# A change to a kernel

A Trainium2 kernel in raw Bass. Each change is traced through the code before it is run; then its result is given, and at the end why.

## The inputs

From the reference program:

~~~python
D_MODEL = 1024
BATCH = 1
SEQ = 1024
DEPTH = 1
CHUNK = 64
EPS = 1e-6
SSD_HEADS = 16
SSD_HEAD_DIM = 64
SSD_INNER = SSD_HEADS * SSD_HEAD_DIM
SSD_GROUPS = 4
SSD_HPG = SSD_HEADS // SSD_GROUPS
SSD_STATE = 128
SSD_CONV = 4
SSD_CONV_CH = SSD_INNER + 2 * SSD_GROUPS * SSD_STATE
HG_HEADS = 8
HG_KDIM = 128
HG_VDIM = 128
HG_K = HG_HEADS * HG_KDIM
HG_V = HG_HEADS * HG_VDIM
MIX_WIDTH = SSD_INNER + HG_V
IN_SIZES = (SSD_INNER, SSD_CONV_CH, SSD_HEADS, HG_K, HG_K, HG_V, HG_V)
IN_COLS = SSD_INNER + SSD_CONV_CH + SSD_HEADS + 2 * HG_K + 2 * HG_V
PEER_HEADS = 8
PEER_KEYS = 128
PEER_EXPERTS = PEER_KEYS * PEER_KEYS
PEER_TOPK = 16
PEER_QDIM = 256
PEER_HALF = PEER_QDIM // 2
PEER_BLOCK = 128
kernel_name = "hymba_ssd_hgrn2_peer_block"
_drawn_inputs = setup_inputs
def setup_inputs(seed: int = 0) -> dict:
    key = jax.random.key(seed)
    ks = jax.random.split(key, 20)
    f32 = jnp.float32
    nrm = lambda k, shape, sc: jax.random.normal(k, shape, f32) * sc
    dt0 = jnp.exp(jax.random.uniform(ks[4], (DEPTH, SSD_HEADS), f32, np.log(1e-3), np.log(1e-1)))
    return {
        "x": nrm(ks[0], (BATCH, SEQ, D_MODEL), 1.0),
        "ln_mix_w": 1.0 + nrm(ks[1], (DEPTH, D_MODEL), 0.05),
        "w_in": nrm(ks[2], (DEPTH, D_MODEL, IN_COLS), D_MODEL ** -0.5),
        "conv_w": nrm(ks[3], (DEPTH, SSD_CONV, SSD_CONV_CH), SSD_CONV ** -0.5),
        "conv_b": nrm(ks[5], (DEPTH, SSD_CONV_CH), 0.02),
        "dt_bias": dt0 + jnp.log(-jnp.expm1(-dt0)),
        "a_log": jnp.log(jax.random.uniform(ks[6], (DEPTH, SSD_HEADS), f32, 1.0, 16.0)),
        "d_skip": 1.0 + nrm(ks[7], (DEPTH, SSD_HEADS), 0.1),
        "ssd_norm_w": 1.0 + nrm(ks[8], (DEPTH, SSD_INNER), 0.05),
        "lb_logits": 1.0 + nrm(ks[9], (DEPTH + 1, HG_K), 0.1),
        "hg_norm_w": 1.0 + nrm(ks[10], (DEPTH, HG_V), 0.05),
        "w_out": nrm(ks[11], (DEPTH, MIX_WIDTH, D_MODEL), MIX_WIDTH ** -0.5),
        "ln_ffn_w": 1.0 + nrm(ks[12], (DEPTH, D_MODEL), 0.05),
        "w_query": nrm(ks[13], (DEPTH, D_MODEL, PEER_HEADS * PEER_QDIM), D_MODEL ** -0.5),
        "sub_keys": nrm(ks[14], (DEPTH, PEER_HEADS, 2, PEER_KEYS, PEER_HALF), PEER_HALF ** -0.5),
        "u_table": nrm(ks[15], (DEPTH, PEER_EXPERTS, D_MODEL), D_MODEL ** -0.5),
        "v_table": nrm(ks[16], (DEPTH, PEER_EXPERTS, D_MODEL), 0.5),
        "ln_final_w": 1.0 + nrm(ks[17], (D_MODEL,), 0.05),
    }
def setup_inputs(seed=0):
    import zlib
    import numpy as np
    out = dict(_drawn_inputs(seed))
    spreads = {}
    factors = {'lb_logits': 4.035}
    for name, (base, spread) in spreads.items():
        noise = np.random.default_rng([zlib.crc32(name.encode()), seed]).standard_normal(out[name].shape)
        drawn = base * np.exp(spread * noise) if base else spread * noise
        out[name] = __import__('jax').numpy.asarray(drawn.astype(out[name].dtype))
    for name, factor in factors.items():
        out[name] = (out[name] * factor).astype(out[name].dtype)
    return out
~~~

## The kernel

This version passes the check below. Parts that the changes do not touch are left out, as marked.

~~~python
from contextlib import ExitStack
import concourse.bass as bass
from concourse import mybir
ALU = mybir.AluOpType
ACT = mybir.ActivationFunctionType
AX = mybir.AxisListType
F32 = mybir.dt.float32
U32 = mybir.dt.uint32
P = 128
SEQ, D = 1024, 1024
NB = SEQ // P
KT = D // P
EPS = 1e-6
HALF, HC = SEQ // 2, NB // 2
GROUPS, HPG, HD = 4, 4, 64
XW = HPG * HD
# ... lines 17 to 23 left out
HEADS = 8
HG_COLS = 4 * P
HG_PARTS = [slice(0, P), slice(P, 2 * P), slice(2 * P, HG_COLS)]
HG_PIECES = 2 + NB // 2
HEAD_PARTS = [[0], [1], [2, 3], [4, 5]]
LEVELS = 7
MIX = 2 * D
# ... lines 31 to 36 left out
DB = NB // 2
# ... lines 38 to 40 left out
GE = 8
NG = KEYS // GE
SLOTS = 2 * GE
UT = 3
# ... lines 45 to 47 left out
RING = 5
OB = 3
SELB = 64
MB = DB - 1
PAIR = 2 * DB * P
LOW = -3.0e38
def cols(c):
    return slice(c * P, (c + 1) * P)
# ... lines 56 to 73 left out
def past(count):
    return count + 1
# ... lines 76 to 103 left out
        right = m[:, :, 1, :]
# ... lines 105 to 114 left out
def input_norm(nc, x, ln_w, w_ssd, C, hnT, w_group, group_in):
    with ExitStack() as ctx:
        def sb(name, shape, dt=F32):
            return ctx.enter_context(nc.sbuf_tensor("nrm_" + name, shape, dt))
# ... lines 119 to 127 left out
        ss = sb("ss", [P, NB])
        rs = sb("rs", [P, NB])
        lnw = sb("lnw", [P, KT])
        BANKS = 4
        ps = ctx.enter_context(nc.psum_tensor("nrm_ps", [P, BANKS, 512], F32))
# ... lines 133 to 204 left out
        def sb(name, shape, dt=F32):
            return ctx.enter_context(nc.sbuf_tensor("head_" + name, shape, dt))
# ... lines 207 to 219 left out
        self.gs = [sb("gs0", [P, HC, P])]
        self.gend = sb("gend", [P, NB])
        self.G, self.k, self.q, self.ke, self.qs = [[flat[:, i * HALF:(i + 1) * HALF]] for i in range(5)]
        self.W = [flat[:, 5 * HALF:(5 + LEVELS) * HALF].rearrange("p (j l) -> p j l", j=LEVELS)]
# ... lines 224 to 227 left out
        self.q_ready, self.v_ready, self.g_ready = sem("q_ready"), sem("v_ready"), sem("g_ready")
        self.span, self.decayed, self.weighted = sem("span"), sem("decayed"), sem("weighted")
        self.own_prep = sem("own_prep")
    def second(self, nc, ctx):
        def sb(name, shape):
            return ctx.enter_context(nc.sbuf_tensor("head_" + name, shape, F32))
# ... lines 234 to 239 left out
def heads_act(nc, act, H, n, half, part, raw):
    raw_q, raw_f, raw_g = raw
    G, W = H.G[half], H.W[half]
# ... lines 243 to 248 left out
    elif part in (1, 2):
# ... lines 250 to 258 left out
def heads_dve(nc, dve, prep, H, u, half, part, reset, raw_v):
    n = u * 2 + half
    G, W, k, q, ke, qs = H.G[half], H.W[half], H.k[half], H.q[half], H.ke[half], H.qs[half]
# ... lines 262 to 301 left out
def ssd(nc, w, w_in, w_ssd, par, w_hg, lb_logits, C, hnT, Y, spent, hw, H):
    with ExitStack() as ctx:
        def sb(name, shape, dt=F32):
            return ctx.enter_context(nc.sbuf_tensor("ssd_" + name, shape, dt))
# ... lines 306 to 311 left out
        def psum(name, shape):
            return ctx.enter_context(nc.psum_tensor("ssd_" + name, shape, F32))
# ... lines 314 to 328 left out
        awide = sb("awide", [P, HPG, P])
        natural = sb("natural", [P, 3 * P])
        dec = sb("dec", [P, HPG, P])
        att = sb("att", [P, HPG, P])
# ... lines 333 to 336 left out
        state = sb("state", [P, HPG, HD])
        ps_piece = psum("ps_piece", [P, 2, 512])
        ps_cb = psum("ps_cb", [P, 512])
        ps_turn = psum("ps_turn", [P, 512])
        ps_rows = psum("ps_rows", [P, HPG, P])
        ps_y = psum("ps_y", [P, 2, HPG, HD])
        ps_state = psum("ps_state", [P, 512])
# ... lines 344 to 346 left out
        piece_made, piece_out = sem("piece_made"), sem("piece_out")
# ... lines 348 to 353 left out
        stage_a, natural_out = sem("stage_a"), sem("natural_out")
        diff_ready, dec_ready, att_ready = sem("diff_ready"), sem("dec_ready"), sem("att_ready")
        stage_b, chunk_done, state_ready = sem("stage_b"), sem("chunk_done"), sem("state_ready")
# ... lines 357 to 363 left out
        def _(sp):
# ... lines 365 to 372 left out
            with sp.Fori(1, GROUPS) as u:
                for i, part in enumerate(SSD_PARTS):
                    sp.wait_ge(piece_made, past(u * 2 * SSD_PIECES - (SSD_PIECES - 2 * i - 1 if i < CT else 0)))
                    sp.dma_start(w[:, :, part], w_ssd[bass.ds(u, 1), :, :, part].rearrange("o p k c -> p (o k) c")
# ... lines 377 to 381 left out
        def _(pool):
            nc.gpsimd.memset(raw[:, 0, :, 0:PAD], 0.0).then_inc(padded, 1)
            with pool.Fori(0, GROUPS) as u:
                for c in range(NB):
                    if c % HC == 0:
# ... lines 387 to 393 stand in the diff
            def piece(u, half, p):
                if half == 0 and (p % 2 == 0 or p == 1):
                    pe.wait_ge(w_in[p // 2 if p % 2 == 0 else CT], (u + 1) * 16)
                n = (u * 2 + half) * SSD_PIECES + p
                if not (isinstance(n, int) and n < 2):
                    pe.wait_ge(piece_out, past(n - 1))
                bank = ps_piece[:, p % 2, :]
                for k in range(KT):
                    if p % 2 == 0:
                        i = p // 2
                        mm = nc.tensor.matmul(bank, w[:, k, i * P:(i + 1) * P],
                                              hnT[:, half, k, :],
                                              start=(k == 0), stop=(k == KT - 1))
                    else:
                        mm = nc.tensor.matmul(bank[:, 0:XW + HPG], hnT[:, half, k, cols(p // 2)],
                                              w[:, k, CT * P:SSD_COLS], start=(k == 0), stop=(k == KT - 1))
                mm.then_inc(piece_made, 1)
            def head_piece(half, p):
                pe.wait_ge(head_in, 16 * KT)
                pe.wait_ge(piece_out, past(GROUPS * 2 * SSD_PIECES + half * HG_PIECES + p - 1))
                bank = ps_piece[:, p % 2, :]
                for kt in range(KT):
                    wk = first_weights(Y, kt)
                    if p < 2:
                        mm = nc.tensor.matmul(bank, wk[:, p * P:(p + 1) * P], hnT[:, half, kt, :],
                                              start=(kt == 0), stop=(kt == KT - 1))
                    else:
                        mm = nc.tensor.matmul(bank[:, 0:2 * P], hnT[:, half, kt, cols(p - 2)],
                                              wk[:, 2 * P:4 * P], start=(kt == 0), stop=(kt == KT - 1))
                mm.then_inc(piece_made, 1)
            def sums(n, half):
# ... lines 425 to 428 left out
                nc.tensor.matmul(ps_sum[:, 0:m], C["tri"][:], av, start=True, stop=True)
                nc.tensor.matmul(ps_sum[:, m:2 * m], C["ones"][:], av, start=True, stop=True).then_inc(summed, 1)
            def body(u, last):
                for c in range(NB):
                    half = c // HC
                    if c % HC == 0:
                        pe.wait_ge(activated, past((u * 2 + half + 1) * CT))
                    pe.wait_ge(wide_ready, past(u * NB + c + 1))
                    pe.wait_ge(att_ready, past(u * NB + c))
# ... lines 438 to 446 stand in the diff
                    else:
                        for p in HEAD_PARTS[c % HC]:
                            head_piece(half, p)
                    if c % HC == HC - 2 and not (last and half == 1):
                        sums(u * 2 + half + 1, 1 - half)
                    pe.wait_ge(state_ready, past(u * NB + c + 1))
                    pe.wait_ge(chunk_done, past(u * NB + c))
                    pe.wait_ge(att_ready, past(u * NB + c + 1))
                    nc.tensor.matmul(ps_y[:, 0].rearrange("p r d -> p (r d)"), xc[:, 3, cols(c)],
                                     state[:].rearrange("p r d -> p (r d)"), start=True, stop=True)
                    for r in range(HPG):
                        nc.tensor.matmul(ps_y[:, 1, r, :], att[:, r, :], xdt[:, r, :], start=True, stop=True)
                    nc.tensor.matmul(ps_state[:, 0:XW], natural[:, 2 * P:3 * P],
                                     xdte[:].rearrange("p r d -> p (r d)"), start=True, stop=True).then_inc(stage_b, 1)
            for half in range(2):
                for p in range(SSD_PIECES):
                    piece(0, half, p)
# ... lines 464 to 466 left out
        def _(act):
# ... lines 468 to 470 left out
            def out(u, half, p):
# ... lines 472 to 475 left out
                if p % 2 == 0:
                    nc.scalar.activation(raw[:, half, p // 2, PAD:PAD + HALF], ps_piece[:, p % 2, :],
                                         ACT.Copy).then_inc(piece_out, 1)
                else:
                    nc.scalar.activation(rawz[:, half * HC + p // 2, :], ps_piece[:, p % 2, 0:XW + HPG],
                                         ACT.Copy).then_inc(piece_out, 1)
            def head_out(half, p):
                act.wait_ge(piece_made, past(GROUPS * 2 * SSD_PIECES + half * HG_PIECES + p + 1))
                bank = ps_piece[:, p % 2, 0:HALF if p < 2 else 2 * P]
                nc.scalar.activation(first_piece(Y, half, p), bank, ACT.Copy).then_inc(piece_out, 1)
# ... lines 486 to 505 left out
            def body(u, last):
                for c in range(NB):
                    half = c // HC
                    act.wait_ge(stage_a, past(u * NB + c + 1))
                    act.wait_ge(chunk_done, past(u * NB + c))
                    nc.scalar.activation(natural[:], ps_turn[:, 0:3 * P], ACT.Copy).then_inc(natural_out, 1)
# ... lines 512 to 541 left out
        def _(dve):
# ... lines 543 to 601 left out
            def body(u, last):
                pu = pr[:, bass.ds(u, 1), :].rearrange("p o c -> p (o c)")
                for c in range(NB):
# ... lines 605 to 608 left out
                    if c == 0:
                        dve.wait_ge(stage_b, past(u * NB))
                        nc.vector.memset(state[:], 0.0).then_inc(state_ready, 1)
                    def wide(ap):
                        return ap[:, c, :].unsqueeze(2).to_broadcast([P, HPG, HD])
                    dve.wait_ge(stage_a, past(u * NB + c + 1))
                    dve.wait_ge(stage_b, past(u * NB + c))
# ... lines 616 to 627 left out
                    nc.vector.tensor_tensor(att[:], dec[:], ps_cb[:, 0:P].unsqueeze(1).to_broadcast([P, HPG, P]),
                                            ALU.mult).then_inc(att_ready, 1)
                    if not (last and half == 1):
                        prepare(u + half, 1 - half, c % HC)
                    else:
                        if c % HC == 0:
# ... lines 634 to 637 left out
                            dve.wait_ge(piece_out, past(GROUPS * 2 * SSD_PIECES + HG_PIECES))
                        heads_dve(nc, dve, head_prep, H, 0, 0, c % HC, C["reset"][:, 0:HALF], first_raw(Y, 0)[3])
                    dve.wait_ge(stage_b, past(u * NB + c + 1))
                    own.done(nc.vector.tensor_tensor(state[:], state[:], wide(decay_all), ALU.mult))
                    ins = nc.vector.tensor_tensor(state[:], state[:],
                                                  ps_state[:, 0:XW].rearrange("p (r d) -> p r d", r=HPG), ALU.add)
                    own.done(ins)
                    if c < NB - 1:
                        dve.sem_inc(state_ready, 1)
                    own.done(nc.vector.tensor_tensor(y[:], ps_y[:, 0], wide(from_start), ALU.mult))
                    own.done(nc.vector.tensor_tensor(y[:], y[:], ps_y[:, 1], ALU.add))
                    own.done(nc.vector.tensor_tensor(y[:], y[:], skip[:], ALU.add))
                    own.done(nc.vector.tensor_tensor(
                        Y[:, c, bass.ds(u * XW, XW)], y[:].rearrange("p r d -> p (r d)"), zs[:, c, :], ALU.mult))
# ... lines 652 to 658 left out
def hgrn(nc, w_hg, C, hnT, Y, osq, ysq, sel, sel_zeroed, H):
    with ExitStack() as ctx:
        def sb(name, shape, dt=F32):
            return ctx.enter_context(nc.sbuf_tensor("hg_" + name, shape, dt))
# ... lines 663 to 668 left out
        def psum(name, shape):
            return ctx.enter_context(nc.psum_tensor("hg_" + name, shape, F32))
        H.second(nc, ctx)
        w = H.w
        raw_q = sb("raw_q", [P, SEQ])
        raw_f = sb("raw_f", [P, SEQ])
        raw_vg = sb("raw_vg", [P, NB, 2 * P])
        junk = sb("junk", [P, P])
# ... lines 677 to 688 stand in the diff
        stage_a, stage_b, mask_done = sem("stage_a"), sem("stage_b"), sem("mask_done")
        ken_ready, att_ready, state_ready = sem("ken_ready"), sem("att_ready"), sem("state_ready")
        o_squared, o_gated, kept = sem("o_squared"), sem("o_gated"), sem("kept")
# ... lines 692 to 697 stand in the diff
            with eng.Fori(0, HEADS - 1) as u:
                body(u, False)
            body(HEADS - 1, True)
        @block.sync
        def _(sp):
            prime(sp, primed)
            with sp.Fori(2, HEADS) as u:
                for i, part in enumerate(HG_PARTS):
                    sp.wait_ge(piece_made, past(u * 2 * HG_PIECES - (HG_PIECES - i - 1 if i < 2 else 0)))
                    sp.dma_start(w[:, :, part], w_hg[bass.ds(u, 1), :, :, part].rearrange("o p k c -> p (o k) c")
# ... lines 708 to 713 left out
        def _(pe):
            def piece(u, half, p):
                if half == 0 and p <= 2:
                    pe.wait_ge(H.w_in[p], u * 16)
                n = (u * 2 + half) * HG_PIECES + p
                pe.wait_ge(piece_out, past(n - 1))
                bank = ps_piece[:, p % 2, :]
                for kt in range(KT):
                    if p < 2:
                        mm = nc.tensor.matmul(bank, w[:, kt, p * P:(p + 1) * P],
                                              hnT[:, half, kt, :],
                                              start=(kt == 0), stop=(kt == KT - 1))
                    else:
# ... lines 727 to 757 stand in the diff
        def _(act):
            def first_out(half, p):
                place = (raw_q, raw_f)[p][:, half * HALF:(half + 1) * HALF] if p < 2 else raw_vg[:, half * HC + p - 2, :]
                nc.scalar.activation(place, first_piece(Y, half, p), ACT.Copy).then_inc(piece_out, 1)
            def out(u, half, p):
                n = u * 2 + half
                act.wait_ge(piece_made, past(n * HG_PIECES + p + 1))
                if p < 2:
                    nc.scalar.activation((raw_q, raw_f)[p][:, half * HALF:(half + 1) * HALF], ps_piece[:, p % 2, :],
                                         ACT.Copy).then_inc(piece_out, 1)
                else:
                    if p == 2:
                        act.wait_ge(H.v_ready, past(n - 1))
                    nc.scalar.activation(raw_vg[:, half * HC + p - 2, :], ps_piece[:, p % 2, 0:2 * P],
                                         ACT.Copy).then_inc(piece_out, 1)
            def prepare(n, half, part):
                if part == 3:
                    return
                if part == 0:
# ... lines 777 to 804 stand in the diff
                act.dma_start(sel[:, pairs, 0:P // SELB].rearrange("a i q two t -> a i (q two t)"),
                              zero[:].unsqueeze(1).to_broadcast([P, KEYS // 4, 2 * P])).then_inc(sel_zeroed, 16)
            act.sem_inc(piece_out, HG_PIECES)
            for p in range(HG_PIECES):
# ... lines 809 to 811 left out
        def _(dve):
            prep = Own(dve, H.own_prep, 1)
            nc.vector.memset(masked[:], 0.0).then_inc(cleared, 1)
            dve.wait_ge(cleared, past(1))
            def prepare(u, half, part):
                if part == 0:
# ... lines 818 to 853 stand in the diff
            heads(dve, body)
            dve.wait_ge(kept, past(HEADS))
def need(eng, sem, count):
    if count > 0:
        eng.wait_ge(sem, count)
class Route:
    def __init__(self, nc, ctx):
        def sb(name, shape, dt=F32):
            return ctx.enter_context(nc.sbuf_tensor("route_" + name, shape, dt))
        def sem(name):
            return ctx.enter_context(nc.semaphore("route_" + name))
        self.ut = sb("ut", [P, 2, KT, P])
        self.wk = sb("wk", [P, WK])
        self.xg = sb("xg", [P, KT, 2 * P])
        self.qs = sb("qs", [P, 2, 2 * P])
# ... lines 869 to 882 left out
        flat = self.ut[:].rearrange("p s k c -> p (s k c)")
# ... lines 884 to 960 left out
def mix_out(nc, x, w_out, mix_w, ffn_w, w_route, sel, sel_zeroed, C, Y, osq, ysq, xnT, R):
    with ExitStack() as ctx:
        def sb(name, shape, dt=F32):
            return ctx.enter_context(nc.sbuf_tensor("mo_" + name, shape, dt))
# ... lines 965 to 970 left out
        def psum(name, shape):
            return ctx.enter_context(nc.psum_tensor("mo_" + name, shape, F32))
# ... lines 973 to 976 left out
        ss = sb("ss", [P, NB])
# ... lines 978 to 1057 left out
                        mm = nc.tensor.transpose(bank[:, j, :], Y[:, b, k * P:(k + 1) * P], C["ident"][:])
# ... lines 1059 to 1065 left out
                    mm = nc.tensor.transpose(ps_x[:, j, :], Y[:, b, D + k * P:D + (k + 1) * P], C["ident"][:])
# ... lines 1067 to 1129 left out
        def _(act):
# ... lines 1131 to 1159 left out
            for b in range(NB):
# ... lines 1161 to 1181 left out
                nc.scalar.activation(Y[:, b, D:MIX], Y[:, b, 0:D], ACT.Square,
                                     accum_out=ss[:, b:b + 1]).then_inc(h_squared, 1)
# ... lines 1184 to 1223 left out
        def _(dve):
# ... lines 1225 to 1262 left out
            for b in range(NB):
# ... lines 1264 to 1266 left out
                nc.vector.tensor_tensor(Y[:, b, 0:D], ps_h[:].rearrange("p a c -> p (a c)"), xr,
                                        ALU.add).then_inc(h_ready, 1)
# ... lines 1269 to 1273 left out
                nc.vector.tensor_scalar(ss[:, b:b + 1], ss[:, b:b + 1], 1.0 / D, EPS, ALU.mult,
                                        ALU.add).then_inc(h_meaned, 1)
# ... lines 1276 to 1280 left out
                nc.vector.scalar_tensor_tensor(out=Y[:, b, D:MIX], in0=Y[:, b, 0:D], scalar=rs[:, b:b + 1], in1=fw,
# ... lines 1282 to 1286 left out
def peer(nc, w_route, u_cols, v_cols, u_rows, v_rows, fin_w, sel, C, Y, hnT, R, out):
    with ExitStack() as ctx:
        def sb(name, shape, dt=F32):
            return ctx.enter_context(nc.sbuf_tensor("peer_" + name, shape, dt))
        def sem(name):
            return ctx.enter_context(nc.semaphore("peer_" + name))
        def psum(name, shape):
            return ctx.enter_context(nc.psum_tensor("peer_" + name, shape, F32))
        ur = sb("ur", [P, RING, D])
        vr = sb("vr", [P, RING, D])
        va = sb("va", [P, GE, D // 2])
# ... lines 1298 to 1300 left out
        first_key = sb("first_key", [P, MB * P], U32)
# ... lines 1302 to 1309 left out
        ps_q = psum("ps_q", [P, 2, 2 * P])
        ps_s = psum("ps_s", [P, 2, 2, KEYS])
        ps_t = psum("ps_t", [P, 4, P])
        ps_d = psum("ps_d", [P, 2, 512])
        ps_o = psum("ps_o", [P, OB, 512])
        xT = hnT[:, 0]
        vb = hnT[:, 1]
        ut, wk, qs, xg, picks = [R.ut[:, 0], R.ut[:, 1], ut2[:]], R.wk, R.qs, R.xg, R.picks
        fw = wk[:, 0:D]
        mflat = mt[:].rearrange("p s c -> p (s c)")
        hot_a = [mflat[:, i * 512:(i + 1) * 512].rearrange("p (q c) -> p q c", q=4) for i in range(2)]
        hot_b = [mflat[:, 1024 + i * 512:1024 + (i + 1) * 512].rearrange("p (q c) -> p q c", q=4) for i in range(2)]
# ... lines 1322 to 1328 stand in the diff
            return DB + r // (2 * PH * TOPK) * 2 + r // TOPK % 2
        def ht(e, tb=None):
            s = e % GE
            cut = slice(0, 512) if tb is None else cols(tb)
            return Y[:, s // 2, D + s % 2 * 512:D + (s % 2 + 1) * 512][:, cut]
        def v_tile(e, half):
            return (va[:], vb)[half][:, e % GE, :]
        def m_tile(e):
            return mt[:, e // 2 % 2, :].rearrange("p (q two t) -> p q two t", two=2, t=SELB)[:, :, e % 2, :]
        fw_in = sem("fw_in")
        split_done, pick_turned, pick_out = sem("split_done"), sem("pick_turned"), sem("pick_out")
        hot_a_ready, hot_b_ready, sel_made, staged = sem("hot_a_ready"), sem("hot_b_ready"), sem("sel_made"), sem("staged")
        last_apart, last_ready = sem("last_apart"), sem("last_ready")
        sel_out = [sem(f"sel_out{i}") for i in range(4)]
        x_turned, x_out = sem("x_turned"), sem("x_out")
        u_in, m_in, v_in = ([sem(f"u_in{i}") for i in range(UT)], [sem(f"m_in{i}") for i in range(2)],
# ... lines 1345 to 1354 left out
        M_GROUPS = MB * P // 4
        PER_BATCH = SELB // 4
        HALVES = 2 * MB * P // SELB
# ... lines 1358 to 1360 left out
        def sel_stores(i):
            return 16 * stage_parts(i) * ((HALVES - 1 - i) // 4 + 1)
# ... lines 1363 to 1379 left out
            return 2 if m == 0 else 4
        @block.sync
        def _(sp):
            sp.dma_start(wk[:, 0:WQ], w_route[1, :, 0:WQ]).then_inc(R.wq_in[1], 16)
# ... lines 1384 to 1389 stand in the diff
                for i in range(parts):
                    bs = slice(i * 4 // parts, (i + 1) * 4 // parts)
# ... lines 1392 to 1400 stand in the diff
            for g in range(NG):
                for e in range(g * GE + UT, min((g + 1) * GE + UT, KEYS)):
                    sp.wait_ge(s_made, e - UT + 1)
                    sp.dma_start(ut[e % UT], u_cols[e]).then_inc(u_in[e % UT], 16)
                    if e == (g + 1) * GE - 1:
                        need(sp, o_made, g * GE)
                        sp.dma_start(vb, v_cols[g, 1]).then_inc(v_in[1], 16)
                if g + 1 < NG:
                    sp.wait_ge(o_made, g * GE + GE // 2)
                    sp.dma_start(va[:], v_cols[g + 1, 0]).then_inc(v_in[0], 16)
            sp.wait_ge(written, NB * 16)
        @block.gpsimd
        def _(pool):
            def u_row(r):
                pool.wait_ge(R.routed, DU + r // TOPK + 1)
                need(pool, dot_done, r - RING + 1)
                pool.indirect_dma_start(ur[:, r % RING, :], None, u_rows,
                                        bass.IndirectOffsetOnAxis(ap=index[:, r // TOPK % 4, r % TOPK:r % TOPK + 1], axis=0)
                                        ).then_inc(got_u[r % RING], 16)
            def v_row(r):
                pool.wait_ge(R.routed, DU + r // TOPK + 1)
                need(pool, comb_done, r - RING + 1)
# ... lines 1423 to 1431 stand in the diff
                for r in (2 * p + RING, 2 * p + 1 + RING):
                    if r < ROWS:
                        u_row(r)
# ... lines 1435 to 1438 left out
        def _(pe):
            def query(i):
# ... lines 1441 to 1443 left out
                for p in range(2):
                    for k in range(KT):
                        mm = nc.tensor.matmul(ps_q[:, p, :], wq[:, k, p * P:(p + 1) * P], xg[:, k, :],
                                              start=(k == 0), stop=(k == KT - 1))
                mm.then_inc(R.q_made, 1)
            def score(i):
# ... lines 1450 to 1452 left out
                for j in range(2):
                    for p in range(2):
                        mm = nc.tensor.matmul(ps_s[:, j, p, :], qs[:, p, cols(j)], wkeys[:, p, :],
                                              start=True, stop=True)
                mm.then_inc(R.scores_made, 1)
            def turn_x(r):
                b, part = DB + 2 + r // 2, r % 2
                need(pe, x_out, r)
                pe.wait_ge(pick_out, MB)
                for j in range(4):
                    k = part * 4 + j
                    mm = nc.tensor.transpose(ps_t[:, j, :], Y[:, b, D + k * P:D + (k + 1) * P], C["ident"][:])
                mm.then_inc(x_turned, 1)
            def turn_picks(b):
                pe.wait_ge(split_done, 1)
                need(pe, pick_out, b)
                for i, part in enumerate((D_FIRST, D_SECOND, D_GATE)):
                    mm = nc.tensor.transpose(ps_t[:, i, :], picks[part][:, cols(DB - MB + b)], C["ident"][:])
                mm.then_inc(pick_turned, 1)
            turn_picks(0)
            turn_picks(1)
            for j in range(M_GROUPS):
# ... lines 1475 to 1480 left out
                for q in range(4):
                    mm = nc.tensor.matmul(ps_o[:, j % 2, q * P:(q + 1) * P], hot_a[j % 2][:, q, :], hot_b[j % 2][:, q, :],
                                          start=True, stop=True)
                mm.then_inc(sel_made, 1)
            pe.wait_ge(staged, 2 * M_GROUPS)
            for slot in range(PAIRS):
# ... lines 1487 to 1495 left out
                if s < GE:
# ... lines 1497 to 1499 left out
                    for k in range(KT):
                        mm = nc.tensor.matmul(ps_d[:, e % 2, :], ut[e % UT][:, k, :], xT[:, k, :],
                                              start=(k == 0), stop=(k == KT - 1))
                    mm.then_inc(s_made, 1)
                else:
# ... lines 1505 to 1509 left out
                    for j in range(GE):
# ... lines 1511 to 1513 left out
                        mm = nc.tensor.matmul(ps_o[:, o % OB, :], ht(e, tb), v_tile(e, half),
# ... lines 1515 to 1517 left out
        def _(act):
# ... lines 1519 to 1526 left out
            def gates(n):
                act.wait_ge(R.best_ready, n + 1)
                nc.scalar.activation(R.gx[:], R.best[:], ACT.Exp, bias=R.neg[:],
                                     accum_out=R.gsum[:]).then_inc(R.gates_ready, 1)
# ... lines 1531 to 1588 left out
            def square(f):
# ... lines 1590 to 1595 left out
                nc.scalar.activation(Y[:, b, D:MIX], Y[:, b, 0:D], ACT.Square,
                                     accum_out=fss[:, f:f + 1]).then_inc(f_squared, 1)
# ... lines 1598 to 1764 left out
def block_program(nc, x, ln_w, w_ssd, par, w_hg, lb_logits, w_out, mix_w, ffn_w, w_route, u_cols, v_cols, u_rows, v_rows,
                  fin_w, sel, out):
    with ExitStack() as ctx:
        C = {n: ctx.enter_context(nc.sbuf_tensor(n, [P, P], F32)) for n in ("ident", "ones", "tri", "below")}
        hnT = ctx.enter_context(nc.sbuf_tensor("hnT", [P, 2, KT, HALF], F32))
        Y = ctx.enter_context(nc.sbuf_tensor("Y", [P, NB, MIX], F32))
# ... lines 1771 to 1773 left out
        with nc.sbuf_tensor("reset", [P, SEQ], F32) as reset, nc.sbuf_tensor("lmask", [P, LEVELS + 1, P], F32) as lmask:
            C["reset"], C["lmask"] = reset, lmask
            with nc.sbuf_tensor("w_group", [P, KT, SSD_COLS], F32) as w_group, ExitStack() as held:
# ... lines 1777 to 1836 left out
~~~

## The check

Each version is built for the chip and then run in the instruction-level simulator with its race detector on. The run must end, and the outputs must be finite and agree with the reference within bounds. A version can fail by a data race, a semaphore race, a deadlock, NaN or inf, wrong values, a read of memory that it has not written, or a refusal by the build. The simulator fills memory that was never written with NaN and refuses most reads of bytes that still belong to an earlier tile. The race detector takes semaphore waits and drains, with what follows from them, as order. Queue order serves between TensorE's matmuls and transposes, except in the row-tile case below; on another engine it does not order a compute instruction's write after an earlier compute instruction's read, whatever the distance. It also counts as data races, when nothing orders them, two engines on one PSUM bank and 32-partition quadrant, reads included; two matmuls from different row tiles of one tiling mode into one bank and quadrant; and two Pool instructions in which different Q7 cores both read or both write the same 16 partitions, the cores being counted from each operand's start partition. A wait on an engine's compute instruction covers its earlier compute instructions. Most reads of SBUF or PSUM bytes last written under another tensor's name are refused, padding included.

## Change 1, to the kernel above

~~~diff
--- before.py
+++ after.py
@@ -387,7 +387,7 @@
                         pool.wait_ge(dt_ready, past(u * 2 + c // HC + 1))
                     pool.wait_ge(stage_a, past(u * NB + c))
                     nc.gpsimd.tensor_tensor(awide[:], a[:, c, :].unsqueeze(2).to_broadcast([P, HPG, P]),
-                                            C["ones"][:].unsqueeze(1).to_broadcast([P, HPG, P]),
+                                            C["tri"][:].unsqueeze(1).to_broadcast([P, HPG, P]),
                                             ALU.mult).then_inc(wide_ready, 1)
         @block.tensor
         def _(pe):
@@ -438,9 +438,8 @@
                     nc.tensor.matmul(ps_cb[:, 0:P], xc[:, 2, cols(c)], xc[:, 3, cols(c)], start=True, stop=True)
                     for i in range(3):
                         nc.tensor.transpose(ps_turn[:, i * P:(i + 1) * P], xc[:, i, cols(c)], C["ident"][:])
-                    for r in range(HPG):
-                        mm = nc.tensor.matmul(ps_rows[:, r, :], awide[:, r, :], C["tri"][:], start=True, stop=True)
-                    mm.then_inc(stage_a, 1)
+                    nc.tensor.matmul(ps_rows[:].rearrange("p r l -> p (r l)"), C["ones"][:],
+                                     awide[:].rearrange("p r l -> p (r l)"), start=True, stop=True).then_inc(stage_a, 1)
                     if not last:
                         piece(u + 1, half, 2 * (c % HC))
                         piece(u + 1, half, 2 * (c % HC) + 1)
@@ -677,12 +676,15 @@
         ss = sb("ss", [P, NB])
         masked = sb("masked", [P, LEVELS + 1, P])
         att = sb("att", [P, P])
+        att2 = sb("att2", [P, P])
         ken = sb("ken", [P, P])
+        ken2 = sb("ken2", [P, P])
         state = sb("state", [P, P])
         zero = sb("zero", [P, 2 * P])
         ps_piece = psum("ps_piece", [P, 2, 512])
         ps_att = psum("ps_att", [P, LEVELS + 1, P])
         ps_turn = psum("ps_turn", [P, 512])
+        ps_turn2 = psum("ps_turn2", [P, 512])
         ps_o = psum("ps_o", [P, 512])
         ps_state = psum("ps_state", [P, 512])
         piece_made, piece_out = sem("piece_made"), sem("piece_out")
@@ -692,6 +694,10 @@
         cleared, y_squared = sem("cleared"), sem("y_squared")
         zero_ready = plain_sem("zero_ready")
         block = ctx.enter_context(nc.Block())
+        def att_bank(c, lag):
+            return ps_piece[:].rearrange("p b (j l) -> p (b j) l", l=P) if lag and c % 2 else ps_att
+        def turn_bank(c, lag):
+            return (ps_turn2 if lag and c % 2 else ps_turn)[:, 0:P]
         def part_of(t, c):
             return t[c // HC][:, cols(c % HC)]
         def heads(eng, body):
@@ -727,31 +733,44 @@
                         mm = nc.tensor.matmul(bank[:, 0:2 * P], hnT[:, half, kt, cols(p - 2)],
                                               w[:, kt, 2 * P:4 * P], start=(kt == 0), stop=(kt == KT - 1))
                 mm.then_inc(piece_made, 1)
+            def first_stage(u, c, lag):
+                half = c // HC
+                if c % HC == 0:
+                    pe.wait_ge(H.weighted, past((u * 2 + half + 1) * (LEVELS + 2)))
+                    pe.wait_ge(H.v_ready, past(u * 2 + half + 1))
+                pe.wait_ge(att_ready, past(u * NB + c - lag))
+                pe.wait_ge(ken_ready, past(u * NB + c - lag))
+                bank, turn = att_bank(c, lag), turn_bank(c, lag)
+                for j in range(LEVELS):
+                    weighted = H.W[half][:, j, cols(c % HC)]
+                    right = weighted.rearrange("p (b two h) -> p b two h", two=2, h=P >> (j + 1))
+                    nc.tensor.matmul(bank[:, j, 0:P // 2], weighted, right[:, :, 1, :], start=True, stop=True)
+                nc.tensor.matmul(bank[:, LEVELS, :], part_of(H.k, c), part_of(H.q, c), start=True, stop=True)
+                nc.tensor.transpose(turn, part_of(H.ke, c), C["ident"][:]).then_inc(stage_a, 1)
+            def second_stage(u, c, lag):
+                half = c // HC
+                ken_c, att_c = (ken2 if c % 2 and lag else ken), (att2 if c % 2 and lag else att)
+                pe.wait_ge(state_ready, past(u * NB + c + 1))
+                pe.wait_ge(o_gated, past(u * NB + c))
+                pe.wait_ge(o_squared, past(u * NB + c))
+                pe.wait_ge(ken_ready, past(u * NB + c + 1))
+                nc.tensor.matmul(ps_state[:, 0:P], ken_c[:], H.v[half][:, c % HC, :], start=True, stop=True)
+                nc.tensor.matmul(ps_o[:, 0:P], part_of(H.qs, c), state[:], start=True, stop=False)
+                pe.wait_ge(att_ready, past(u * NB + c + 1))
+                nc.tensor.matmul(ps_o[:, 0:P], att_c[:], H.v[half][:, c % HC, :], start=False,
+                                 stop=True).then_inc(stage_b, 1)
             def body(u, last):
+                if last:
+                    pe.wait_ge(piece_out, past(HEADS * 2 * HG_PIECES))
+                    first_stage(u, 0, 1)
                 for c in range(NB):
-                    half = c // HC
-                    if c % HC == 0:
-                        pe.wait_ge(H.weighted, past((u * 2 + half + 1) * (LEVELS + 2)))
-                        pe.wait_ge(H.v_ready, past(u * 2 + half + 1))
-                    pe.wait_ge(att_ready, past(u * NB + c))
-                    pe.wait_ge(ken_ready, past(u * NB + c))
-                    for j in range(LEVELS):
-                        weighted = H.W[half][:, j, cols(c % HC)]
-                        right = weighted.rearrange("p (b two h) -> p b two h", two=2, h=P >> (j + 1))
-                        nc.tensor.matmul(ps_att[:, j, 0:P // 2], weighted, right[:, :, 1, :], start=True, stop=True)
-                    nc.tensor.matmul(ps_att[:, LEVELS, :], part_of(H.k, c), part_of(H.q, c), start=True, stop=True)
-                    nc.tensor.transpose(ps_turn[:, 0:P], part_of(H.ke, c), C["ident"][:]).then_inc(stage_a, 1)
                     if not last:
+                        first_stage(u, c, 0)
                         for p in HEAD_PARTS[c % HC]:
-                            piece(u + 1, half, p)
-                    pe.wait_ge(state_ready, past(u * NB + c + 1))
-                    pe.wait_ge(o_gated, past(u * NB + c))
-                    pe.wait_ge(o_squared, past(u * NB + c))
-                    pe.wait_ge(ken_ready, past(u * NB + c + 1))
-                    nc.tensor.matmul(ps_state[:, 0:P], ken[:], H.v[half][:, c % HC, :], start=True, stop=True)
-                    nc.tensor.matmul(ps_o[:, 0:P], part_of(H.qs, c), state[:], start=True, stop=False)
-                    pe.wait_ge(att_ready, past(u * NB + c + 1))
-                    nc.tensor.matmul(ps_o[:, 0:P], att[:], H.v[half][:, c % HC, :], start=False, stop=True).then_inc(stage_b, 1)
+                            piece(u + 1, c // HC, p)
+                    elif c + 1 < NB:
+                        first_stage(u, c + 1, 1)
+                    second_stage(u, c, 1 if last else 0)
             pe.sem_inc(piece_made, 2 * HG_PIECES)
             heads(pe, body)
         @block.scalar
@@ -777,28 +796,36 @@
                     act.wait_ge(piece_out, past((n + 1) * HG_PIECES))
                 hb, ht = slice(half * HC, (half + 1) * HC), slice(half * HALF, (half + 1) * HALF)
                 heads_act(nc, act, H, n, half, part, (raw_q[:, ht], raw_f[:, ht], raw_vg[:, hb, P:2 * P]))
+            def ken_out(u, c, lag):
+                act.wait_ge(stage_a, past(u * NB + c + 1))
+                act.wait_ge(stage_b, past(u * NB + c - lag))
+                nc.scalar.activation((ken2 if lag and c % 2 else ken)[:], turn_bank(c, lag), ACT.Copy).then_inc(ken_ready, 1)
+            def square_out(u, c):
+                act.wait_ge(o_gated, past(u * NB + c + 1))
+                if c == 0:
+                    act.wait_ge(kept, past(u))
+                act.wait_ge(o_squared, past(u * NB + c))
+                nc.scalar.activation(junk[:], ps_o[:, 0:P], ACT.Square,
+                                     accum_out=ss[:, c:c + 1]).then_inc(o_squared, 1)
             def body(u, last):
+                if last:
+                    ken_out(u, 0, 1)
                 for c in range(NB):
                     half = c // HC
-                    act.wait_ge(stage_a, past(u * NB + c + 1))
-                    act.wait_ge(stage_b, past(u * NB + c))
-                    nc.scalar.activation(ken[:], ps_turn[:, 0:P], ACT.Copy).then_inc(ken_ready, 1)
                     if not last:
+                        ken_out(u, c, 0)
                         for p in HEAD_PARTS[c % HC]:
                             out(u + 1, half, p)
                     if not (last and half == 1):
                         prepare(u * 2 + half + 1, 1 - half, c % HC)
+                    if last and c + 1 < NB:
+                        ken_out(u, c + 1, 1)
+                    square_out(u, c)
                     if last and half == 1:
                         for b in (2 * (c % HC), 2 * (c % HC) + 1):
                             act.wait_ge(y_squared, past(b))
                             nc.scalar.activation(raw_f[:], Y[:, b, 0:D], ACT.Square,
                                                  accum_out=ysq[:, b:b + 1]).then_inc(y_squared, 1)
-                    act.wait_ge(o_gated, past(u * NB + c + 1))
-                    if c == 0:
-                        act.wait_ge(kept, past(u))
-                    act.wait_ge(o_squared, past(u * NB + c))
-                    nc.scalar.activation(junk[:], ps_o[:, 0:P], ACT.Square,
-                                         accum_out=ss[:, c:c + 1]).then_inc(o_squared, 1)
             act.wait_ge(zero_ready, 1)
             for part in range(P // SELB):
                 pairs = slice(part * KEYS // 4, (part + 1) * KEYS // 4)
@@ -818,36 +845,51 @@
                     dve.wait_ge(piece_out, past((u * 2 + half + 1) * HG_PIECES))
                 heads_dve(nc, dve, prep, H, u, half, part, C["reset"][:, half * HALF:(half + 1) * HALF],
                           raw_vg[:, half * HC:(half + 1) * HC, 0:P])
+            def attend(u, c, lag):
+                bank = att_bank(c, lag)
+                if lag:
+                    dve.wait_ge(att_ready, past(u * NB + c))
+                dve.wait_ge(stage_a, past(u * NB + c + 1))
+                for j in range(LEVELS):
+                    h = P >> (j + 1)
+                    def right(ap):
+                        return ap[:, j, :].rearrange("p (b two h) -> p b two h", two=2, h=h)[:, :, 1, :]
+                    nc.vector.tensor_tensor(right(masked[:]), bank[:, j, 0:P // 2].rearrange("p (b h) -> p b h", h=h),
+                                            right(C["lmask"][:]), ALU.mult)
+                nc.vector.tensor_tensor(masked[:, LEVELS, :], bank[:, LEVELS, :], C["lmask"][:, LEVELS, :],
+                                        ALU.mult).then_inc(mask_done, 1)
+                dve.wait_ge(mask_done, past(u * NB + c + 1))
+                dve.wait_ge(stage_b, past(u * NB + c - lag))
+                nc.vector.tensor_reduce((att2 if lag and c % 2 else att)[:], masked[:].rearrange("p j l -> p l j"), AX.X,
+                                        ALU.add).then_inc(att_ready, 1)
+            def advance(u, c):
+                half = c // HC
+                if c % HC == 0:
+                    dve.wait_ge(H.g_ready, past(u * 2 + half + 1))
+                dve.wait_ge(stage_b, past(u * NB + c + 1))
+                if c < NB - 1:
+                    dve.wait_ge(state_ready, past(u * NB + c + 1))
+                    nc.vector.scalar_tensor_tensor(out=state[:], in0=state[:], scalar=H.gend[:, c:c + 1],
+                                                   in1=ps_state[:, 0:P], op0=ALU.mult,
+                                                   op1=ALU.add).then_inc(state_ready, 1)
+                nc.vector.tensor_tensor(Y[:, c, bass.ds(D + u * P, P)], ps_o[:, 0:P], H.gs[half][:, c % HC, :],
+                                        ALU.mult).then_inc(o_gated, 1)
             def body(u, last):
                 dve.wait_ge(stage_b, past(u * NB))
                 nc.vector.memset(state[:], 0.0).then_inc(state_ready, 1)
+                if last:
+                    attend(u, 0, 1)
                 for c in range(NB):
                     half = c // HC
-                    if c % HC == 0:
-                        dve.wait_ge(H.g_ready, past(u * 2 + half + 1))
-                    dve.wait_ge(stage_a, past(u * NB + c + 1))
-                    for j in range(LEVELS):
-                        h = P >> (j + 1)
-                        def right(ap):
-                            return ap[:, j, :].rearrange("p (b two h) -> p b two h", two=2, h=h)[:, :, 1, :]
-                        nc.vector.tensor_tensor(right(masked[:]), ps_att[:, j, 0:P // 2].rearrange("p (b h) -> p b h", h=h),
-                                                right(C["lmask"][:]), ALU.mult)
-                    nc.vector.tensor_tensor(masked[:, LEVELS, :], ps_att[:, LEVELS, :], C["lmask"][:, LEVELS, :],
-                                            ALU.mult).then_inc(mask_done, 1)
-                    dve.wait_ge(mask_done, past(u * NB + c + 1))
-                    dve.wait_ge(stage_b, past(u * NB + c))
-                    nc.vector.tensor_reduce(att[:], masked[:].rearrange("p j l -> p l j"), AX.X,
-                                            ALU.add).then_inc(att_ready, 1)
+                    if not last:
+                        attend(u, c, 0)
                     if not (last and half == 1):
                         prepare(u + half, 1 - half, c % HC)
-                    dve.wait_ge(stage_b, past(u * NB + c + 1))
-                    if c < NB - 1:
-                        dve.wait_ge(state_ready, past(u * NB + c + 1))
-                        nc.vector.scalar_tensor_tensor(out=state[:], in0=state[:], scalar=H.gend[:, c:c + 1],
-                                                       in1=ps_state[:, 0:P], op0=ALU.mult,
-                                                       op1=ALU.add).then_inc(state_ready, 1)
-                    nc.vector.tensor_tensor(Y[:, c, bass.ds(D + u * P, P)], ps_o[:, 0:P], H.gs[half][:, c % HC, :],
-                                            ALU.mult).then_inc(o_gated, 1)
+                    if last and c + 1 < NB and c != HC - 1:
+                        attend(u, c + 1, 1)
+                    advance(u, c)
+                    if last and c == HC - 1:
+                        attend(u, c + 1, 1)
                 dve.wait_ge(o_squared, past((u + 1) * NB))
                 nc.vector.tensor_scalar(osq[:, :, bass.ds(u, 1)].rearrange("p c o -> p (c o)"), ss[:], 1.0, None,
                                         ALU.mult).then_inc(kept, 1)
@@ -1322,7 +1364,7 @@
         Q = KEYS // 2 * SELB // 4
         def wide(t):
             return t.rearrange("p k c -> p (k c)").rearrange("p (e d) -> p e d", d=D)
-        stage = [wide(va[:]), wide(vb), Y[:, 0:4, D:MIX], ur[:, 0:4, :]]
+        stage = [wide(va[:]), wide(vb), Y[:, 0:4, D:MIX], vr[:, 0:4, :]]
         wq = wk[:, 0:WQ].rearrange("p (k c) -> p k c", k=KT)
         wkeys = wk[:, WQ:WK].rearrange("p (a c) -> p a c", a=2)
         def row_block(r):
@@ -1384,6 +1426,10 @@
             sp.dma_start(wk[:, WQ:WK], w_route[1, :, WQ:WK]).then_inc(R.keys_in[1], 16)
             for x in range(HALVES):
                 batch, hh = x // 2, x % 2
+                if x == HALVES - 2:
+                    sp.wait_ge(pick_turned, MB)
+                    for e in range(UT):
+                        sp.dma_start(ut[e], u_cols[e]).then_inc(u_in[e], 16)
                 sp.wait_ge(staged, 2 * (PER_BATCH * (batch + 1) - 1) + hh + 1)
                 to = sel[:, hh * 32:(hh + 1) * 32, (DB - MB) * P // SELB + batch].rearrange("a i two t -> a i (two t)")
                 parts = stage_parts(x % 4)
@@ -1392,9 +1438,6 @@
                     sp.dma_start(to[:, i * 32 // parts:(i + 1) * 32 // parts, :],
                                  stage[x % 4][:, bs, :].rearrange("p g (i f) -> p (g i) f", f=2 * SELB)
                                  ).then_inc(sel_out[x % 4], 16)
-            sp.wait_ge(pick_turned, MB)
-            for e in range(UT):
-                sp.dma_start(ut[e], u_cols[e]).then_inc(u_in[e], 16)
             for i in range(2):
                 sp.wait_ge(sel_out[i], sel_stores(i))
             sp.dma_start(va[:], v_cols[0, 0]).then_inc(v_in[0], 16)
@@ -1423,9 +1466,9 @@
                 pool.indirect_dma_start(vr[:, r % RING, :], None, v_rows,
                                         bass.IndirectOffsetOnAxis(ap=index[:, r // TOPK % 4, r % TOPK:r % TOPK + 1], axis=0)
                                         ).then_inc(got_v[r % RING], 16)
-            pool.wait_ge(sel_out[3], sel_stores(3))
             for r in range(RING):
                 u_row(r)
+            pool.wait_ge(sel_out[3], sel_stores(3))
             for r in range(RING):
                 v_row(r)
             for p in range(PAIRS):
~~~

### Trace

1. Hunks in order.
 - ssd Pool: `awide` is built with `C["tri"]` instead of `C["ones"]`.
 - ssd PE: four matmuls into `ps_rows` become one with stationary `ones`; `stage_a` still +1.
 - hgrn: new SBUF `att2`, `ken2`; new PSUM `ps_turn2`.
 - `att_bank`, `turn_bank`: odd blocks of head 7 use `ps_piece` and `ps_turn2`.
 - hgrn PE, ACT, DVE: bodies split into helpers; head 7 runs its first stage one block ahead; `square_out` moves before the `ysq` squares; the `g_ready` wait moves into `advance`.
 - peer: `stage[3]` moves from `ur` to `vr`.
 - peer SP: the first three `ut` loads move to `x == HALVES - 2`.
 - peer Pool: the `sel_out[3]` wait moves behind the first five `u_row`.

2. ssd values. Old: out[m, r, l] = Σ_k a[k,r]·tri[k,l], equal for every m. New: Σ_k 1·a[k,r]·tri[k,l], the same sum. The output is 4·128 = 512 fp32, one bank; the moving operand is a contiguous 128×512 SBUF view. Pool keeps `wait_ge(stage_a, past(u*NB + c))`, and the new matmul, the only printed reader of `awide`, carries `stage_a`.

3. PSUM in hgrn: `ps_piece` 2 banks, `ps_att` 8·128·4 B = 4096 B = 2, `ps_turn`, `ps_turn2`, `ps_o`, `ps_state` 1 each: 8 of 8. The Trainium skill, "PSUM — Partial Sum Buffer", gives eight banks of 2 KiB per partition. SBUF grows by 1 KiB per partition; the total cannot be formed. The `ps_piece` view has 2·4 = 8 slots of 128, matching `ps_att`.

4. Is `ps_piece` free for head 7? `piece_out` counts: `sem_inc` 6 plus first outs (loop body left out), then 12 per head for u = 0..6; `n = (u*2+half)*6 + p` numbers 96 pieces, and PE waits `past(HEADS*2*HG_PIECES)` = past(96), the last `out` copy. First write into it, `first_stage(7,1,1)`, follows that wait.

5. Head 7 order, base 56. PE: F0, F1, S0, F2, S1, F3, S2, F4, S3, F5, S4, … F7, S6, S7. DVE: memset, A0, prep0, A1, V0, prep1, A2, V1, prep2, A3, V2, prep3, V3, A4, A5, V4, A6, V5, A7, V6, V7. ACT: K0, prep0, K1, Q0, prep1, K2, Q1, prep2, K3, Q2, prep3 (returns), K4, Q3, K5, Q4, …
 All of `stage_a`, `stage_b`, `att_ready`, `ken_ready`, `mask_done`, `o_gated`, `o_squared` still rise once per block in block order.

6. Bank reuse. F(c) waits `att_ready` and `ken_ready` ≥ 56+c−1, meaning A(c−2) and K(c−2) are done, the last readers of the same-parity banks. For c = 0 the wait is 55, which covers head 6 block 6 only, yet head 6 block 7 also used `ps_att` and `ps_turn` (lag 0). Is that open? PE's preceding `second_stage(6,7,0)` waited `ken_ready` and `att_ready` ≥ past(56), which closes it. DVE on `ps_piece` while PE writes `ps_att` are different banks.

7. `att`/`att2`, `ken`/`ken2`. A(c) and K(c) wait `stage_b` ≥ 56+c−1, S(c−2) done, the last reader of that copy. For c = 0: A0 follows `dve.wait_ge(stage_b, past(u*NB))` = 56. K0 waits only 55 directly, but follows `square_out(6,7)`, whose wait `o_gated` ≥ 56 came from an `advance` that waited `stage_b` ≥ 56; `ken` of block 55 is therefore read. `att2` and `ken2` are written whole by A1 and K1 before S1, which waits 58 on both semaphores.

8. `masked`. With lag, A(c) can directly follow the reduce of A(c−1) (A4, A5). The added `dve.wait_ge(att_ready, past(u*NB + c))` orders the write after that read. Without lag, the `stage_a` wait comes from a PE stage that waited the same count.

9. Deadlock at the half boundary? F4 needs `weighted` and `v_ready` of n = 15, from ACT prep0–2 and DVE prep0–3, and stands before S3 on PE. DVE prep3 follows V2 (needs S2, before F4) and precedes V3. ACT prep2 follows Q1 (needs V1, which precedes DVE prep2). V3 needs S3, S3 needs F4, Q2 (`o_squared` ≥ 59), V2, K3, A3, all earlier. A4 is placed after V3; S4 follows F5, which needs A3 and K3 only. K4 needs F4 and S2; Q3 needs V3. The interleaving of ACT and DVE prep parts gains only K(c+1), A(c+1) between them: A1 needs F1 (needs counts 56, met); K2 needs F2 and S0; F2 needs A0, K0; A3 needs F3 and S1; S1 needs Q0, which follows ACT prep0 as in the old order. The inner waits of `heads_act`/`heads_dve` are left out. No cycle shows in the printed waits.

10. Non-last heads: PE, ACT and DVE sequences equal the old ones except `g_ready`. DVE now runs `prepare(u+half, 1-half, 0)` before that wait; `H.gs[half]` is read only in `advance`, after it. Preps write the other half's buffers. With lag, F(c+1) reads `W`, `k`, `q`, `ke` earlier, under the same `weighted` wait; head 7 half 1 has no preps to overwrite them. `square_out` keeps all three waits; moving it ahead of the `raw_f` squares touches different memory.

11. `stage[3]` in `vr`. HALVES = 2·3·128/64 = 12, so `stage[3]` is used at x = 3, 7, 11, and `sel_stores(3)` covers (11−3)//4+1 = 3 rounds. `v_row` now follows that wait. `vr` is written under its own name by the staging copies (lines left out), which index `stage`. `u_row` now writes `ur` without the wait; `ur` is no longer a stage. Its index read keeps `R.routed`. Whether `ur` has another early user is left out.

12. `ut` loads at x = 10. `ut[0]`, `ut[1]` are `R.ut`, whose `flat` view serves as route scratch, plausibly `picks`; `pick_turned` ≥ 3 covers PE's transposes of `picks`. Removed from in front: `staged` waits for x = 10, 11; the wait for x = 9, 2·(16·5−1)+2 = 160 of 192, has passed. By then groups up to j = 79 are staged, and block 2 begins at j = 64, so all three `turn_picks` precede; no deadlock. The staging of the last groups uses `hot_a`, `hot_b` (in `mt`), `ps_o`, and the stages, none in `ut`. Other readers of `flat` and the definition of `ut2` are left out. `u_in` counts are unchanged.

13. Weighing. No printed line yields a fault: values are preserved, PSUM fits exactly, every lagged reuse has a closing wait. The riskiest new accesses are K0 writing `ken` and F0 writing `ps_att` with waits of 55, closed by `second_stage(6,7,0)`'s waits at past(56) and `square_out`'s `o_gated` wait, and the earlier `ut` loads, closed by `sp.wait_ge(pick_turned, MB)`. Residual risk is a race in unprinted peer lines. The forecast is a pass.

Verdict before the run: it passes the check (chance of passing: 77 in 100).

### Result

The version passed the check. It also gave the right result on a Trainium2 chip.

## Why change 1 passed

A near version failed with a data race:

~~~text
PsumBankConflict: PSUM bank conflict (core 0): Activation READ(hg_ps_turn) and the earlier PE WRITE(hg_ps_turn) both use PSUM bank 4, partitions 0-31, and nothing orders them: the earlier instruction is PE instruction #2402 and engine Activation is only synchronized with PE instructions through #2393.
Prior Instruction I-3444 :  PE Matmult out=[dt.float32@hg_ps_turn_set+128:[[512, 128], [1, 128]]] in=[dt.float32@ident_set:[[128, 128], [1, 128]], dt.float32@w_group_set+1664:[[6176, 128], [1, 128]]] start_tensor_calc=True stop_tensor_calc=True is_transpose=True tile_size=(128, 128) tile_position=(0, 0)  update:S[hg_stage_a]++1
[cut]
~~~

From that version to this one:

~~~diff
--- before.py
+++ after.py
@@ -685,4 +685,5 @@
         ps_att = psum("ps_att", [P, LEVELS + 1, P])
         ps_turn = psum("ps_turn", [P, 512])
+        ps_turn2 = psum("ps_turn2", [P, 512])
         ps_o = psum("ps_o", [P, 512])
         ps_state = psum("ps_state", [P, 512])
@@ -697,5 +698,5 @@
             return ps_piece[:].rearrange("p b (j l) -> p (b j) l", l=P) if lag and c % 2 else ps_att
         def turn_bank(c, lag):
-            return ps_turn[:, P:2 * P] if lag and c % 2 else ps_turn[:, 0:P]
+            return (ps_turn2 if lag and c % 2 else ps_turn)[:, 0:P]
         def part_of(t, c):
             return t[c // HC][:, cols(c % HC)]
@@ -847,4 +848,6 @@
             def attend(u, c, lag):
                 bank = att_bank(c, lag)
+                if lag:
+                    dve.wait_ge(att_ready, past(u * NB + c))
                 dve.wait_ge(stage_a, past(u * NB + c + 1))
                 for j in range(LEVELS):
~~~

The most fragile place is the last head's one-block lead on TensorE. `first_stage(u, c + 1, 1)` waits for `ken_ready` and `att_ready` only up to `past(u * NB + c)` (its line `past(u * NB + c - lag)` with its own `c` one higher), so the transpose of block c+1 may run while ScalarE still copies block c's transpose in `ken_out`. The waits keep apart only blocks of equal parity.

The near version put odd blocks in `ps_turn[:, P:2 * P]`: other columns, same bank. Its message names a PE transpose into `hg_ps_turn_set+128` updating `hg_stage_a`, and an Activation read of `hg_ps_turn`, likely `ken_out` of the preceding even block, whose `stage_a` wait covers only its own first stage. The Trainium skill, "PSUM — Partial Sum Buffer", states that two engines on one bank and quadrant collide even at disjoint columns; the message agrees. `(ps_turn2 if lag and c % 2 else ps_turn)[:, 0:P]` gives odd blocks a separate bank, the eighth of eight. Heads without lag share `ps_turn` safely because their `ken_ready` wait covers the previous block's copy.

The second difference, `dve.wait_ge(att_ready, past(u * NB + c))` in `attend`, orders the writes to `masked` after the previous reduce, which PE's lagged wait no longer covers. The check does not count VectorE queue order for a write after a read; a failure from dropping that line alone is not run.

The trace in hindsight. Step 6 decided it: F(c) waits for K(c−2) and A(c−2), the last readers of same-parity banks, with step 3 counting `ps_turn2` as a bank of its own (2+2+1+1+1+1 = 8). Step 8 closed `masked`. None of these steps holds a falsehood. Step 13 ranked K0, F0 and the `ut` loads as riskiest; the near version's fault lay in the `ps_turn` split. Steps 4, 9, 11 and 12 rested on left-out lines, and step 12 guessed "plausibly `picks`" and that all `turn_picks` precede group 79. The pass settles those doubts for the check: SBUF fits, no cycle at the half boundary, no race on `ur`, `vr` or `ut`.

To carry over. When TensorE is pipelined one block ahead and its waits are relaxed by one, check that each PSUM tile it alternates into is a separate bank, not other columns of the same bank. Check also which same-engine write-after-read orders had come through the relaxed wait.
